# A change to a kernel

A Trainium2 kernel in raw Bass. Each change is traced through the code before it is run; then its result is given, and at the end why.

## The inputs

From the reference program:

~~~python
D_MODEL = 2048
BATCH = 1
SEQ = 256
DEPTH = 1
MEM_LEN = 256
MEM_HEADS = 4
MEM_HEAD_DIM = D_MODEL // MEM_HEADS
SC_W = D_MODEL // 4
SC_K = 3
RW_HEAD_DIM = 64
RW_W = D_MODEL // 4
RW_HEADS = RW_W // RW_HEAD_DIM
RW_LORA_W = 96
RW_LORA_A = 96
RW_LORA_G = 256
RW_DECAY_SCALE = math.exp(-0.5)
RW_LN_EPS = 64e-5
RET_HEADS = 4
RET_DK = 128
RET_DV = 2 * RET_DK
RET_CHUNK = 128
RET_LN_EPS = 1e-5
NSA_HEADS = 8
NSA_KV_HEADS = 2
NSA_DH = 64
NSA_GROUP = NSA_HEADS // NSA_KV_HEADS
CMP_LEN = 32
CMP_STRIDE = 16
CMP_HIDDEN = 256
SEL_BLOCK = 64
SEL_TOP = 16
WINDOW = 512
Q_BLOCK = 128
FFN_DIM = 5632
FFN_K = 3
ROPE_THETA = 10000.0
EPS = 1e-6
N_BRANCH = 4
SC_SIZES = (SC_W, SC_W, SC_W)
RW_SIZES = (RW_W, RW_W, RW_W, RW_LORA_W, RW_LORA_A, RW_LORA_G)
RET_SIZES = (RET_HEADS * RET_DK, RET_HEADS * RET_DK, RET_HEADS * RET_DV, RET_HEADS * RET_DV)
NSA_SIZES = (NSA_HEADS * NSA_DH,) + (NSA_KV_HEADS * NSA_DH,) * 6 + (NSA_HEADS * 3,)
GATE_SIZES = (D_MODEL,) * N_BRANCH
~~~

The reference program's inputs, by name, type and shape:

~~~text
x: float32 [1, 256, 2048]
mem: float32 [1, 256, 2048]
positions: int32 [1, 256]
ln_mix_pre: float32 [1, 2048]
ln_mix_post: float32 [1, 2048]
ln_mem_q: float32 [1, 2048]
ln_mem_kv: float32 [1, 2048]
ln_mem_post: float32 [1, 2048]
ln_ffn_pre: float32 [1, 2048]
ln_ffn_post: float32 [1, 2048]
w_in: float32 [1, 2048, 16088]
sc_conv: float32 [1, 3, 512]
rw_mu: float32 [1, 1984]
rw_w0: float32 [1, 512]
rw_w2: float32 [1, 96, 512]
rw_a0: float32 [1, 512]
rw_a2: float32 [1, 96, 512]
rw_g2: float32 [1, 256, 512]
rw_k_k: float32 [1, 512]
rw_k_a: float32 [1, 512]
rw_r_k: float32 [1, 8, 64]
rw_lnx_g: float32 [1, 512]
rw_lnx_b: float32 [1, 512]
nsa_cmp_pos: float32 [1, 2, 32, 64]
nsa_cmp_w1: float32 [1, 2, 2048, 256]
nsa_cmp_w2: float32 [1, 2, 256, 64]
w_branch: float32 [1, 2560, 2048]
w_out: float32 [1, 2048, 2048]
mem_wq: float32 [1, 2048, 2048]
mem_wkv: float32 [1, 2048, 4096]
mem_wo: float32 [1, 2048, 2048]
ffn_w_up: float32 [1, 2048, 11264]
ffn_conv_w: float32 [1, 3, 11264]
ffn_conv_b: float32 [1, 11264]
ffn_w_down: float32 [1, 5632, 2048]
~~~

## The kernel

This version passes the check below. Parts that the changes do not touch are left out, as marked.

~~~python
import math
from contextlib import ExitStack
import numpy as np
import concourse.bass as bass
from concourse import mybir
D = 2048
T = 256
P = 128
KT = D // P
MEM_HEADS, MEM_DH = 4, 512
RW_TILES, RW_CH = 4, 64
NCH = T // RW_CH
# ... lines 13 to 68 left out
    at, out = {}, 0
    for k, v in cols.items():
        at[k] = (out, v.shape[1])
# ... lines 72 to 91 left out
AT = {}
for _n, _c in enumerate(MIX):
    AT[_c] = _n
# ... lines 95 to 99 left out
SCALED = [("shift", 0), ("shift", 1), ("shift", 2), ("shift", 3), ("shift", 4), ("sc", 0), ("sc", 1), ("sc", 2), ("sc", 3),
          ("kv", 0), ("kv", 1), ("q", 0), ("rq", 0), ("rk", 0), ("rg", 0), ("rg", 1)]
SCALED = {key: n + 1 for n, key in enumerate(SCALED)}
def split_at(m, h):
    return 2 * m + h + 1 if m >= 2 else 2 * h + m + 1
M_WOUT = NMIX
M_MK = M_WOUT + KT
M_MV = M_MK + KT
M_WQ = M_MV + KT
M_WO = M_WQ + KT
M_UP = M_WO + KT
M_DOWN = M_UP + 2 * FT
QUADS = 4
M_END = M_DOWN + 11 * QUADS
FIRST = M_DOWN % 2
V_FIRST = M_MV % 2
R_WOUT = 2
R_OFF = M_WOUT - R_WOUT
PAIR_STEP = 4
R_DOWN = M_DOWN - R_OFF
PIECES = [(FIRST, 0, 1024), (FIRST, 1024, 1024), (1 - FIRST, 0, 1024), (1 - FIRST, 1024, 512), (1 - FIRST, 1536, 512)]
def program(nc, A, const_dram, decay_dram, const_at, out):
    f32, i32 = mybir.dt.float32, mybir.dt.int32
    ALU, ACT, AX = mybir.AluOpType, mybir.ActivationFunctionType, mybir.AxisListType
    MUL, ADD, SUB, MAX, MIN = ALU.mult, ALU.add, ALU.subtract, ALU.max, ALU.min
    ctx = ExitStack()
    with ctx:
        def sb(name, shape, dt=f32):
            return ctx.enter_context(nc.sbuf_tensor(name, shape, dt))
        sems = {}
        def sem(name):
            if name not in sems:
                sems[name] = ctx.enter_context(nc.semaphore(name))
            return sems[name]
# ... lines 134 to 139 left out
        small = sb("small", [P, 400])
# ... lines 141 to 149 left out
        wsplit = [partr(8192, 2, 8, P), partr(10240, 2, 8, P), partr(4096, 2, 8, P), partr(6144, 2, 8, P)]
        H = partr(12288, KT, 2 * T)
        trig = part(20480, 2, 2, T)
# ... lines 153 to 155 left out
        def cc(name):
            a, n = const_at[name]
            return cst[:, a:a + n]
# ... lines 159 to 164 left out
        bank = ctx.enter_context(nc.psum_tensor("bank", [P, 2, 512], f32))
        big = bank[:, :, 0:T]
        sm = ctx.enter_context(nc.psum_tensor("sm", [P, 6, 512], f32))
# ... lines 168 to 198 left out
        sig, cs, dW = sA[0:3]
        aa = slab(21264, 1024)
        gl, kk, tmp, bonus = sB
        Bd, Cd = sD
        Zr, Zk, Zv, Zl = [slab(4112 + 1024 * i, 1024) for i in range(4)]
# ... lines 204 to 211 left out
        hidK = small[:, 80:140].rearrange("p (k c) -> p k c", k=2)
        kc0, kcr, krt = small[:, 140:170], small[:, 170:200], small[:, 200:230]
        kcx = small[:, 230:290].rearrange("p (g h c) -> p g h c", g=2, h=2)
# ... lines 215 to 220 stand in the diff
        pcT = scr[0:64, :].rearrange("p (q t) -> p q t", q=4)
        pu = slab(19472, 768)
        pT = slab(20240, 768)
        rqk = slab(2048, 2048, T)
        rv = slab(12304, 2048).rearrange("p (s c) -> p s c", s=2)
        rg = slab(0, 2048, T)
        rt1, rt2 = slab(8208, 2048, T), slab(10256, 2048, T)
        sT = slab(14352, 1536).rearrange("p (h c) -> p h c", h=4)
        oc, osq = slab(8208, 2048, T), slab(10256, 2048, T)
        rstd4 = slab(2048, 1024, T)
        obr_rw, obr_nsa = s4(Yc), slab(4112, 1024, T)
        memn = part(12288, KT, T)
        memK = memn
        res = part(16384, KT, T)
        sq = part(20480, 2, T)
# ... lines 236 to 238 left out
        X1 = partr(22272, KT, 2 * T)
# ... lines 240 to 246 left out
        root5, eps5 = part(22016, T), part(34832, T)
        X2 = partr(35088, 20, 2 * T)
        yT = part(45328, KT, T)
# ... lines 250 to 252 left out
        def bc(ap, n):
            return ap.unsqueeze(1).to_broadcast([ap.shape[0], n, ap.shape[1]])
        def bl(ap, n):
            return ap.unsqueeze(2).to_broadcast([ap.shape[0], ap.shape[1], n])
# ... lines 257 to 259 left out
            return (sem("half_used"), 2 * (M_DOWN + 11 * quad + 10) + 2) if n else (sem("y_mm"), quad + 1)
# ... lines 261 to 265 left out
            hl, split = [sem(f"half_loaded{i}") for i in range(4)], sem("lo_done")
# ... lines 267 to 291 left out
                    sp.wait_ge(sem("rw_y_mm"), NCH)
# ... lines 293 to 306 left out
                    sp.wait_ge(sem("half_used"), 2 * (M_WOUT - 3) + 2)
                    sp.dma_start(memn, A["memT"]).then_inc(sem("mem_loaded"), 16)
                if j == 3:
                    sp.wait_ge(sem("half_used"), 2 * (M_WOUT - 3) + 2)
# ... lines 311 to 326 left out
        def _(pe):
            outd, half_used, lo_done = sem("chunk_out"), sem("half_used"), sem("lo_done")
            def columns_of(pair, s):
                return bank[:, s, :] if pair == 0 else sm[:, 2 * pair - 2 + s, :]
            def token_half(n, h, s, x, k0, dst, first, last):
                w = wsplit[(2 * n + h) % 4].rearrange("p l k c -> p l (k c)").rearrange("p l (k c) -> p l k c", c=4 * P)
                pe.wait_ge(lo_done, 2 * n + h + 1)
                for j in range(2):
                    k = k0 + 2 * h + j
                    xh, xl = x[:, k, s * P:(s + 1) * P], x[:, k, T + s * P:T + (s + 1) * P]
                    pe.matmul(dst, xh, w[:, 0, j, :], start=first and h == 0 and j == 0, stop=False,
                              skip_group_check=True)
                    pe.matmul(dst, xh, w[:, 1, j, :], start=False, stop=False, skip_group_check=True)
                    mm = pe.matmul(dst, xl, w[:, 0, j, :], start=False, stop=last and h == 1 and j == 1,
                                   skip_group_check=True)
                return mm
            def retention_values(n, step):
# ... lines 344 to 349 left out
                for h, s in order:
# ... lines 351 to 355 left out
                    elif c == 3 and h == 1:
                        mm.then_inc(sem("rv_first"), 1)
            def gate_half(n, h):
                g, i = divmod(MIX[n][1], 16)
                unit, c = divmod(i, 4)
                for s in range(2):
                    if c == 0 and h == 0:
                        if g == 0 and unit == 0:
                            pe.wait_ge(outd, M_GATES - 1 + s)
# ... lines 365 to 371 stand in the diff
                            pe.wait_ge(sem("stream_split"), g)
                    mm = token_half(n, h, s, H, 4 * c, columns_of(unit, s), c == 0, c == 3)
                mm.then_inc(half_used, 1)
# ... lines 375 to 456 left out
            def go(n, h=0):
                while at_half[0] < 2 * n + h:
                    mix_half(*divmod(at_half[0], 2))
                    at_half[0] += 1
# ... lines 461 to 464 left out
                    mm = pe.matmul(sm[:, 5, 0:T], cc("ones128"), src[:, k, :], start=k == 0, stop=k == tiles - 1)
# ... lines 466 to 508 left out
            def rw_bonus():
                pe.wait_ge(sem("rw_g_out"), 1)
                pe.wait_ge(sem("rw_ready"), 1)
                for j in range(2):
                    mm = pe.matmul(sm[:, j, :], cc("ones64"), Zr[:, j * 512:(j + 1) * 512], start=True, stop=True)
# ... lines 514 to 520 stand in the diff
            def rw_s2():
# ... lines 522 to 544 left out
            def four(base, off, fn):
# ... lines 546 to 568 left out
                four(2, 0, lambda r, i: [(G["X"][r, 4 * i + c], X04[r, i])]).then_inc(sem("rw_u_mm"), 1)
# ... lines 570 to 577 left out
                    .then_inc(sem("rw_y_mm"), 1)
# ... lines 579 to 589 left out
                pe.wait_ge(sem("scaled"), SCALED["kv", 0])
# ... lines 591 to 596 left out
                pe.wait_ge(sem("scaled"), SCALED["kv", 1])
# ... lines 598 to 632 left out
                pe.wait_ge(sem("scaled"), SCALED["q", 0])
# ... lines 634 to 658 left out
                    pe.wait_ge(sem("rw_yc"), 2)
# ... lines 660 to 671 left out
            def unit_pv(u):
# ... lines 673 to 680 left out
                for h in range(2):
# ... lines 682 to 684 left out
                    mm = pe.matmul(sm[r, 4 + q % 2, P:T], vtok[:, b, 1, 64 * g:64 * g + 64],
                                   pT[:, 512 + h * P:512 + (h + 1) * P], start=False, stop=False,
                                   skip_group_check=True)
                if b == 1:
                    mm = pe.matmul(sm[:, 4 + q % 2, 0:T], vcx[:, g, :], pcT[:, q, :], start=False, stop=True,
                                   skip_group_check=True)
                mm.then_inc(sem("nsa_pv_mm"), 1)
            def ret_rot():
                pe.wait_ge(sem("nsa_o"), 4)
                pe.wait_ge(sem("scaled"), SCALED["rk", 0])
                for j in range(4):
                    mm = pe.matmul(sm[:, j, :], cc("rot128"), rqk[:, 2 * j:2 * j + 2, :], start=True, stop=True)
                mm.then_inc(sem("ret_mm"), 1)
            def ret_scores():
                pe.wait_ge(sem("ret_vector"), 1)
                for h in range(4):
                    pe.matmul(sm[:, h, 0:T], rqk[:, 4 + h, 0:P], rqk[:, h, :], start=True, stop=True)
                    mm = pe.matmul(sm[:, h, T:T + P], rqk[:, 4 + h, P:T], rqk[:, h, P:T], start=True, stop=True)
# ... lines 703 to 708 stand in the diff
                    pe.matmul(d[:, 0:P], rv[:, 0, i * P:(i + 1) * P], sT[:, h, 0:P], start=True, stop=True)
                    pe.matmul(d[:, P:], rv[:, 0, i * P:(i + 1) * P], sT[:, h, P:T], start=True, stop=False)
                    mm = pe.matmul(d[:, P:T], rv[:, 1, i * P:(i + 1) * P], sT[:, h, T:T + P], start=False, stop=True)
                mm.then_inc(sem("ret_mm"), 1)
# ... lines 713 to 721 stand in the diff
                first_high(0, q)
                first_high(1, q)
                if q == 1:
                    first_low(0, 0).then_inc(half_used, 1)
            first_low(0, 1).then_inc(half_used, 1)
            first_low(1, 0).then_inc(half_used, 1)
            first_low(1, 1).then_inc(half_used, 1)
# ... lines 729 to 829 left out
            go(61, 1)
# ... lines 831 to 840 stand in the diff
            go(NMIX)
            prod_out = sem("prod_out")
# ... lines 843 to 859 left out
                    pe.wait_ge(sem("stream_split"), split[0])
# ... lines 861 to 863 left out
                    pe.wait_ge(sem("stream_split"), split[1])
# ... lines 865 to 900 left out
                pe.wait_ge(sem("y_acc"), value)
                pe.matmul(sm[:, 5, 0:T], cc("ones128"), acc, start=True, stop=True).then_inc(sem("norm_mm"), 1)
            nothing = lambda: None
            pe.wait_ge(sem("branch_out"), 4 * (GROUPS - 1) + 1)
            two_chunks(M_WOUT, X1, sem("stream_split"), 0, (nothing, lambda: merged_turned(GROUPS - 1)))
# ... lines 906 to 909 left out
            two_chunks(M_MK, X2, sem("stream_split"), 4, (nothing, nothing))
# ... lines 911 to 931 left out
                    mm.then_inc(sem("rv_first"), 1)
# ... lines 933 to 965 left out
            two_chunks(M_WQ, X1, sem("stream_split"), 8, (nothing, nothing))
# ... lines 967 to 976 left out
            two_chunks(M_WO, X2, sem("ma_o"), 0, (lambda: turned(3), lambda: values(3)))
            for j in range(2, 4):
                chunk(M_WO + j, one, X2)
            loop(M_WO + 4, 3, X2)
            pe.wait_ge(sem("y_acc"), 33)
# ... lines 982 to 1006 stand in the diff
                if q == 3:
# ... lines 1008 to 1011 left out
            def down_half(quad, c, h, s):
                m = M_DOWN + 11 * quad + c
                k0 = 4 * c + 2 * h
                g, k = (gA, k0) if k0 < 8 else (gB, k0 - 8)
                w = wsplit[(2 * m + h) % 4].rearrange("p l k c -> p l (k c)").rearrange("p l (k c) -> p l k c", c=4 * P)
                if quad == 0 and s == FIRST:
                    pe.wait_ge(sem("g_split"), k0 + 2)
                if c == 0 and h == 0:
                    n = 1 if s == FIRST else 2
                    if quad == 0:
                        pe.wait_ge(prod_out, R_DOWN - 2 + n)
                    else:
                        pe.wait_ge(sem("y_out"), 2 * (quad - 1) + n)
                pe.wait_ge(lo_done, 2 * m + h + 1)
                for j in range(2):
                    x = g[:, k + j, s * P:(s + 1) * P]
                    pe.matmul(bank[:, s, :], x, w[:, 0, j, :], start=k0 + j == 0, stop=False, skip_group_check=True)
                    pe.matmul(bank[:, s, :], x, w[:, 1, j, :], start=False, stop=False, skip_group_check=True)
                    mm = pe.matmul(bank[:, s, :], g[:, k + j, T + s * P:T + (s + 1) * P], w[:, 0, j, :], start=False,
                                   stop=k0 + j == FT - 1, skip_group_check=True)
                if s != FIRST:
                    mm.then_inc(half_used, 1)
                elif c == 10 and h == 1:
# ... lines 1035 to 1040 stand in the diff
                    for h, s in order:
                        down_half(quad, c, h, s)
                    if quad == 0 and c == 0:
                        for s in range(2):
# ... lines 1045 to 1050 stand in the diff
            act.sem_inc(sem("prod_out"), 2)
            act.dma_start(vec[:, :], A["vec"]).then_inc(sem("gains_loaded"), 16)
# ... lines 1053 to 1060 left out
            half_loaded, half_used = [sem(f"half_loaded{i}") for i in range(4)], sem("half_used")
            one = lambda k, v: v
            def high(m, h, at, n=8):
                act.wait_ge(half_loaded[2 * (m % 2) + h], at(8, 16 * (m // 2 + 1)))
                if m >= 2:
                    act.wait_ge(half_used, at(2, 2 * m + h - 3))
                act.activation(wsplit[(2 * m + h) % 4][:, 0, 0:n, :], raw[:, m % 2, h, 0:n, :], cp)                    .then_inc(sem("hi_done"), 1)
# ... lines 1068 to 1101 left out
            def go(n, h=0):
                while at_half[0] < 2 * n + h:
                    k, z = divmod(at_half[0], 2)
                    at_half[0] += 1
                    if z == 0:
                        if k:
                            high(k + 1, 1, one)
                    else:
                        high(k + 2, 0, one)
                        mix_cross(k)
# ... lines 1112 to 1124 left out
                act.wait_ge(sem("scaled"), SCALED["shift", 3])
# ... lines 1126 to 1141 left out
                act.wait_ge(sem("rw_cum"), 3)
# ... lines 1143 to 1164 left out
                act.wait_ge(sem("rw_y_mm"), c + 1)
# ... lines 1166 to 1170 left out
                act.wait_ge(sem("rw_yc"), 1)
                act.activation(Xm, Yc, ACT.Square).then_inc(sem("rw_ysq"), 1)
            def rw_finish2():
                act.wait_ge(sem("rw_yc"), 2)
# ... lines 1175 to 1236 left out
            def obr_high(src, n, x, name, need):
                act.wait_ge(sem(name), need)
                act.activation(X2[:, x:x + n, 0:T], src, cp).then_inc(sem("obr_high"), 1)
            def ret_o():
                act.wait_ge(sem("ret_mm"), 3)
# ... lines 1242 to 1251 stand in the diff
                act.activation(rg, rg, ACT.Silu).then_inc(sem("rg_silu"), 1)
# ... lines 1253 to 1307 left out
            rw_finish2()
# ... lines 1309 to 1315 stand in the diff
                    nsa_pcT()
                unit_pT(u)
            go(58, 1)
# ... lines 1319 to 1326 stand in the diff
            go(66, 1)
            rg_silu()
            go(67, 1)
# ... lines 1330 to 1337 stand in the diff
            go(NMIX)
            def cross_out(m, at, b):
                act.wait_ge(half_used, at(2, 2 * m + 2))
                act.activation(cross[:, b, :], bank[:, b, T:2 * T], cp).then_inc(sem("cross_out"), 1)
            high(M_WOUT + 1, 1, one)
            merged_high(GROUPS - 1)
            def position(m, at):
                high(m + 2, 0, at)
                cross_out(m, at, m % 2)
                high(m + 2, 1, at)
# ... lines 1348 to 1352 left out
                        act.wait_ge(sem("stream_split"), 4)
# ... lines 1354 to 1369 left out
                    act.wait_ge(sem("res_ready"), q + 1)
# ... lines 1371 to 1400 left out
                    act.wait_ge(sem("rv_first"), 2 + quad + 1)
# ... lines 1402 to 1404 left out
                   .then_inc(sem("prod_out"), 1 if n else 3)
# ... lines 1406 to 1427 left out
            def y_weighted(k):
                act.activation(yT[:, k, :], yT[:, k, :], cp, scale=vv("ln_mem_post", k)).then_inc(sem("y_weighted"), 1)
            for j in range(KT):
                position(M_WO + j, one)
                if j:
                    act.wait_ge(sem("y_sq"), 16 + j)
                    y_weighted(j - 1)
            act.wait_ge(sem("norm_mm"), 5)
            act.activation(root5, sm[:, 5, 0:T], ACT.Sqrt, bias=small[:, 391:392], scale=1.0 / D) \
# ... lines 1437 to 1444 stand in the diff
            def ffn_group(i, first, g, head):
                def inner_high(p):
                    act.wait_ge(sem("ffn_product"), i * PAIR_STEP + (2 * first + p + 1))
                    gt = slice(p, p + 1) if head else bass.ds(i * PAIR_STEP + p, 1)
                    act.activation(g[:, gt, 0:T], gtmp.unsqueeze(1), cp).then_inc(sem("g_high"), 1)
# ... lines 1450 to 1458 left out
                    act.activation(ub[:, p % 2, 0, :], ub[:, p % 2, 0, :], ACT.Gelu_apprx_tanh).then_inc(sem("ffn_act"), 1)
# ... lines 1460 to 1469 stand in the diff
                        act.wait_ge(sem("norm_var"), 1)
# ... lines 1471 to 1525 left out
        def _(pool):
            count = [0]
            def link(ins):
                count[0] += 1
                ins.then_inc(sem("pool_step"), 1)
                pool.wait_ge(sem("pool_step"), count[0])
# ... lines 1532 to 1538 left out
            def difference(m):
                a, b, rows, last = SHIFTS[m]
                pool.wait_ge(sem("scaled"), SCALED["shift", m])
# ... lines 1542 to 1548 left out
            pool.wait_ge(sem("rw_cum"), 1)
# ... lines 1550 to 1558 stand in the diff
            pool.memset(blk2[1][:, 960:1028].bitcast(f32), 0.0).then_inc(sem("zeroed"), 1)
            def short_conv(i):
                b, c, x, t = [scb[:, i % 2, s, :] for s in range(3)] + [sct]
                w = [vv("sc_conv", 4 * j + i) for j in range(3)]
                pool.wait_ge(sem("scaled"), SCALED["sc", i])
# ... lines 1564 to 1579 left out
            pool.tensor_copy(hidV[:, :, :, 1, :].rearrange("p k g c -> p (k g) c"),
# ... lines 1581 to 1589 stand in the diff
                    ins = pool.tensor_tensor(x[:, 0:4, :], x[:, 0:4, :], x[:, 4 * q:4 * q + 4, :], ADD)
# ... lines 1591 to 1594 left out
            def y_tile(step, i, n, value, tile):
                squares, sums = y_base[step]
                pool.wait_ge(sem("prod_out"), value)
                pool.tensor_tensor(sq[:, n % 2:n % 2 + 1, :], tile, tile, MUL).then_inc(sem("y_sq"), 1)
                pool.wait_ge(sem("y_sq"), i + (squares + n + 1))
                pool.wait_ge(sem("y_acc"), i + (sums + n + 1))
                pool.tensor_tensor(acc.unsqueeze(1), acc.unsqueeze(1), sq[:, n % 2:n % 2 + 1, :], ADD).then_inc(sem("y_acc"), 1)
            for g in range(GROUPS):
                for unit in (1, 2):
                    pool.wait_ge(sem("branch_out"), 4 * g + unit + 1)
                    ins = pool.tensor_tensor(gts[:, 0], gts[:, 0], gts[:, unit], ADD)
# ... lines 1606 to 1609 left out
            pool.memset(acc, 0.0).then_inc(sem("y_acc"), 1)
# ... lines 1611 to 1615 left out
            pool.wait_ge(sem("prod_out"), M_WO - R_OFF)
            pool.memset(acc, 0.0).then_inc(sem("y_acc"), 1)
# ... lines 1618 to 1636 left out
        def _(dve):
            count = [0]
            def link(ins):
                count[0] += 1
                ins.then_inc(sem("dve_step"), 1)
                dve.wait_ge(sem("dve_step"), count[0])
            def mark(ins, name, n):
                ins.then_inc(sem(name), 1)
                dve.wait_ge(sem(name), n)
# ... lines 1646 to 1654 left out
            def low(m, h, at, n=8):
                dve.wait_ge(sem("hi_done"), at(2, split_at(m, h)))
                w = wsplit[(2 * m + h) % 4]
                tt(w[:, 1, 0:n, :], raw[:, m % 2, h, 0:n, :], w[:, 0, 0:n, :].bitcast(f32), SUB).then_inc(sem("lo_done"), 1)
# ... lines 1659 to 1664 left out
            def evict(n):
# ... lines 1666 to 1669 left out
                if what == "cmp":
                    kv = i // 2
                    dve.wait_ge(sem("half_used"), 2 * n + 2)
                    dve.wait_ge(sem("sc_done"), 4)
                    dve.tensor_copy(hidY[kv], bank[:, (AT["cmp", 0] + kv) % 2, :])\
# ... lines 1675 to 1689 stand in the diff
                    return
# ... lines 1691 to 1710 left out
                else:
                    if i == 0:
# ... lines 1713 to 1718 stand in the diff
                dve.wait_ge(sem("half_used"), 2 * n + 2)
# ... lines 1720 to 1725 left out
            def merged_low(g):
                dve.wait_ge(sem("stream_high"), g + 1)
                tt(X1[:, 4 * g:4 * g + 4, T:2 * T], sm[:, 4:6, :].rearrange("p b (k t) -> p (b k) t", t=T),
                   X1[:, 4 * g:4 * g + 4, 0:T].bitcast(f32), SUB).then_inc(sem("stream_split"), 1)
            at_half = [0]
            def go(n, h=0):
                while at_half[0] < 2 * n + h:
                    k, z = divmod(at_half[0], 2)
                    at_half[0] += 1
                    if z == 0:
# ... lines 1736 to 1743 stand in the diff
            def x_low(q):
                for k in range(4 * q, 4 * q + 4):
                    dve.wait_ge(sem("hsplit_high"), k + 1)
                    mm = stt(H[:, k, T:2 * T], xT[:, k, :], vv("ln_mix_pre", k), H[:, k, 0:T].bitcast(f32), MUL, SUB)
                mm.then_inc(sem("hsplit_low"), 1)
            def scaled(key, last, x, n):
                dve.wait_ge(sem("chunk_out"), AT[last] + 1)
                tt(x, x, bc(rstd[0:x.shape[0], :], n), MUL).then_inc(sem("scaled"), 1)
            def scaled_shift(m):
                a, b, _, last = SHIFTS[m]
                if m == 3:
                    dve.wait_ge(sem("chunk_out"), AT[last] + 1)
                    tt(zp[0:96, 12, 1:257], zp[0:96, 12, 1:257], rstd[0:96, :], MUL)
                    tt(zp[0:120, 13, 1:257], zp[0:120, 13, 1:257], rstd[0:120, :], MUL).then_inc(sem("scaled"), 1)
                else:
                    scaled("shift", last, zp[:, a:b, 1:257], b - a)
# ... lines 1760 to 1771 stand in the diff
            link(tt(sq0[:, 0:2, :], sq0[:, 0:2, :], sq0[:, 2:4, :], ADD))
# ... lines 1773 to 1780 left out
            def reciprocals(x, i, n=1):
                for k in range(i, i + n):
                    mm = dve.reciprocal(x[:, k * T:(k + 1) * T], x[:, k * T:(k + 1) * T])
                return mm
# ... lines 1785 to 1838 left out
            mark(dve.tensor_tensor_scan(cs, seg, sig, 0.0, MUL, ADD), "rw_cum", 2)
# ... lines 1840 to 1845 left out
            go(18)
# ... lines 1847 to 1856 stand in the diff
            go(20)
            mark(dve.tensor_copy(WC.unsqueeze(2), g16(dW)[:, :, 63:64]), "rw_ready", 2)
# ... lines 1859 to 1862 left out
            def obr_low(src, n, x, need):
                dve.wait_ge(sem("obr_high"), need)
                tt(X2[:, x:x + n, T:2 * T], src, X2[:, x:x + n, 0:T].bitcast(f32), SUB) \
                    .then_inc(sem("obr_split"), 1)
# ... lines 1867 to 1918 left out
            def u_out(c):
                dve.wait_ge(sem("rw_u_mm"), c + 1)
                dve.tensor_copy(q2(U), sm[:, 2:4, 0:128]).then_inc(sem("rw_u_out"), 1)
# ... lines 1922 to 1925 left out
                dve.wait_ge(sem("rw_y_mm"), c + 1)
# ... lines 1927 to 1994 left out
            def unit_scale(u):
                q, b = divmod(u, 2)
                dve.wait_ge(sem("nsa_p"), u + 1)
                link(dve.reciprocal(uscl, usum))
                g = gtok.rearrange("p s (q h b) -> p s q h b", h=2, b=3)[:, :, q, :, b + 1]
                us = uscl.rearrange("p (s h) -> p s h", s=2)
                link(tt(us, us, g, MUL))
                p0 = pu[:, 0:256].rearrange("p (h t) -> p h t", h=2)
                p1 = pu[:, 256:768].rearrange("p (h t) -> p h t", h=2)
                tt(p0, p0, bl(uscl[:, 0:2], P), MUL)
                mark(tt(p1, p1, bl(uscl[:, 2:4], T), MUL), "nsa_p_scaled", u + 1)
# ... lines 2006 to 2030 left out
            go(33)
# ... lines 2032 to 2039 stand in the diff
            go(35)
# ... lines 2041 to 2076 left out
            def rw_output(step):
# ... lines 2078 to 2084 left out
                elif step == 2:
                    mark(tt(obr_rw, s4(Yc), s4(gl), MUL), "rw_yc", 3)
# ... lines 2087 to 2105 stand in the diff
            dve.wait_ge(sem("ret_mm"), 2)
            dve.wait_ge(sem("decay_loaded"), 16)
# ... lines 2108 to 2145 stand in the diff
            for g in range(1, GROUPS):
# ... lines 2147 to 2154 left out
            def add_cross(dst, number, b):
                dve.wait_ge(sem("cross_out"), number)
                tt(dst, bank[:, b:b + 1, 0:T], cross[:, b:b + 1, :], ADD).then_inc(sem("prod_out"), 1)
            def crossed(m):
                return m - R_OFF - 1 - (KT if m >= M_WQ else 0)
# ... lines 2160 to 2165 left out
            def position(m, at, dst):
                low(m + 2, 0, at)
                add_cross(dst, at(1, crossed(m)), m % 2)
                low(m + 2, 1, at)
# ... lines 2170 to 2225 left out
            ma_low(2)
# ... lines 2227 to 2262 stand in the diff
                def raw_out(m, s):
                    add_cross(rawu[:, s:s + 1, :], at(1, crossed(m)), s)
                def scaled(m, s):
                    dve.wait_ge(sem("prod_out"), at(1, m - R_OFF + 1))
# ... lines 2267 to 2325 left out
            def out_piece(n):
                s, a, w = PIECES[n]
                stt(yw[:, s, a:a + w], yw[:, s, a:a + w], ymean[:, s:s + 1], resT[:, s, a:a + w], MUL, ADD) \
                    .then_inc(sem("out_ready"), 1)
            for quad in range(QUADS):
                for c in range(11):
# ... lines 2332 to 2340 left out
                    if m + 2 < M_END:
                        low(m + 2, 1, one)
                    if quad == 0 and c == 0:
# ... lines 2344 to 2357 stand in the diff
    return w.reshape(k, P, w.shape[1] // m, m).transpose(2, 1, 0, 3).reshape(w.shape[1] // m, P, k * m)
# ... lines 2359 to 2423 left out
~~~

## The check

Each version is built for the chip and then run in the instruction-level simulator with its race detector on. The run must end, and the outputs must be finite and agree with the reference within bounds. A version can fail by a data race, a semaphore race, a deadlock, NaN or inf, wrong values, a read of memory that it has not written, or a refusal by the build. The simulator fills memory that was never written with NaN and refuses most reads of bytes that still belong to an earlier tile.

## Change 1, to the kernel above

~~~diff
--- before.py
+++ after.py
@@ -215,6 +215,7 @@
         cmx, csum = small[:, 290:306], small[:, 306:322]
         umax, unb, usum, uscl = [small[:, 338 + 4 * i:342 + 4 * i] for i in range(4)]
         ysum, ymean, root5c, rcol = small[:, 360:368].rearrange("p (s q) -> p s q", s=2), small[:, 368:370], small[:, 370:372], small[:, 376:378]
+        vmean = small[:, 380:388]
         mmax, mnb, msum = [small[:, 354 + 2 * i:356 + 2 * i] for i in range(3)]
         esc = slab(0, 240, 15)
         pcs = slab(256, 512, 32)
@@ -365,7 +366,7 @@
                         elif g == 0 and unit < 3:
                             pe.wait_ge(sem("ret_scalar"), 1)
                         elif g == 0:
-                            pe.wait_ge(sem("ret_vector"), 3)
+                            pe.wait_ge(sem("ret_vector"), 2)
                         else:
                             pe.wait_ge(sem("branch_out"), 4 * (g - 1) + unit + 1)
                         if g and unit == 3:
@@ -514,7 +515,7 @@
                 mm.then_inc(sem("rw_bonus_mm"), 1)
             def rw_s1():
                 pe.wait_ge(sem("rw_ready"), 2)
-                pe.wait_ge(sem("rw_bc"), 1)
+                pe.wait_ge(sem("rw_bc"), 2)
                 pe.wait_ge(sem("rw_ready"), 3)
                 per_head(lambda r, g: small_mm(0, r, g, G["B"][r, g], QR[r, g, :, :], w=128)) \
                     .then_inc(sem("rw_s_mm"), 1)
@@ -703,6 +704,7 @@
                 mm.then_inc(sem("ret_mm"), 1)
             def ret_out():
                 pe.wait_ge(sem("ret_sT"), 4)
+                pe.wait_ge(sem("rv_centred"), 1)
                 for i in range(8):
                     h = i // 2
                     d = sm[:, i // 2, i % 2 * T:i % 2 * T + T]
@@ -713,9 +715,8 @@
             def ret_sum(src, need, val, name):
                 pe.wait_ge(sem(need), val)
                 for h in range(4):
-                    for j in range(2):
-                        mm = pe.matmul(sm[:, 4 + h // 2, h % 2 * T:h % 2 * T + T], cc("ones128"), src[:, 2 * h + j, :],
-                                       start=j == 0, stop=j == 1)
+                    mm = pe.matmul(sm[:, 4 + h // 2, h % 2 * T:h % 2 * T + T], cc("ones128"), src[:, 2 * h, :],
+                                   start=True, stop=True)
                 mm.then_inc(sem(name), 1)
             for q in range(4):
                 pe.wait_ge(sem("hsplit_low"), q + 1)
@@ -831,10 +832,8 @@
             ret_scores()
             go(63)
             ret_out()
-            go(64)
-            ret_sum(oc, "ret_scalar", 1, "ret_mm")
-            go(65, 1)
-            ret_sum(osq, "ret_scalar", 2, "ret_mm")
+            go(66)
+            ret_sum(osq, "rv_mean", 2, "ret_mm")
             for g in range(1, GROUPS):
                 go(M_GATES + GROUP_CHUNKS * g + 3)
                 merged_turned(g - 1)
@@ -982,25 +981,30 @@
             pe.matmul(sm[:, 5, 0:T], cc("ones128"), acc, start=True, stop=False)
             pe.wait_ge(sem("last_sq"), 1)
             pe.matmul(sm[:, 5, 0:T], cc("ones128"), sq[:, 1, :], start=False, stop=True).then_inc(sem("norm_mm"), 1)
+            def first_up(c, k0, n):
+                m = M_UP + c
+                w = wsplit[(2 * m + k0 // 8) % 4]
+                for k in range(k0, k0 + n):
+                    pe.matmul(bank[:, m % 2, :], w[:, 0, k % 8, :], X1[:, k, :], start=k == 0, stop=False,
+                              skip_group_check=True)
+                for k in range(k0, k0 + n):
+                    mm = pe.matmul(bank[:, m % 2, T:2 * T], w[:, 1, k % 8, :], X1[:, k, 0:T], start=False,
+                                   stop=k == 15, skip_group_check=True)
+                return mm
             for q in range(4):
-                pe.wait_ge(sem("stream_split"), 12 + q + 1)
-                for c in range(2):
-                    m = M_UP + c
-                    if q == 0:
-                        pe.wait_ge(prod_out, m - R_OFF - 1)
-                    if q % 2 == 0:
-                        pe.wait_ge(lo_done, 2 * m + q // 2 + 1)
-                    w = wsplit[(2 * m + q // 2) % 4]
-                    for k in range(4 * q, 4 * q + 4):
-                        pe.matmul(bank[:, m % 2, :], w[:, 0, k % 8, :], X1[:, k, :], start=k == 0, stop=False,
-                                  skip_group_check=True)
-                    for k in range(4 * q, 4 * q + 4):
-                        mm = pe.matmul(bank[:, m % 2, T:2 * T], w[:, 1, k % 8, :], X1[:, k, 0:T], start=False,
-                                       stop=k == 15, skip_group_check=True)
-                    if q == 1 and c == 0:
-                        mm.then_inc(half_used, 1)
-                    elif q == 3:
-                        mm.then_inc(half_used, 1 + c)
+                for k0, n in ((0, 2), (2, 2)) if q == 0 else ((4 * q, 4),):
+                    pe.wait_ge(sem("stream_split"), 12 + (k0 // 2 + 1 if q == 0 else q + 2))
+                    for c in range(2):
+                        m = M_UP + c
+                        if k0 == 0:
+                            pe.wait_ge(prod_out, m - R_OFF - 1)
+                        if k0 % 8 == 0:
+                            pe.wait_ge(lo_done, 2 * m + q // 2 + 1)
+                        mm = first_up(c, k0, n)
+                        if q == 1 and c == 0:
+                            mm.then_inc(half_used, 1)
+                        elif q == 3:
+                            mm.then_inc(half_used, 1 + c)
                 pe.wait_ge(sem("res_sq"), 9 + q)
                 for k in range(4 * q, 4 * q + 4):
                     mm = pe.matmul(sm[:, 5, 0:T], cc("ones128"), msq[:, k, :], start=k == 0, stop=k == 15)
@@ -1035,6 +1039,8 @@
                     mm.then_inc(sem("y_mm"), 1)
             for quad in range(QUADS):
                 for c in range(11):
+                    if quad == QUADS - 1 and c >= 9:
+                        continue
                     order = [(0, FIRST), (0, 1 - FIRST), (1, FIRST), (1, 1 - FIRST)]
                     if c in (0, 10):
                         order = [(0, FIRST), (1, FIRST), (0, 1 - FIRST), (1, 1 - FIRST)]
@@ -1045,6 +1051,10 @@
                             mm = pe.matmul(sm[:, 5, s * P:s * P + 64], root5[:, s * P:(s + 1) * P], cc("ident")[:, 0:64],
                                            start=True, stop=True)
                         mm.then_inc(sem("res_T_mm"), 1)
+            for s in (FIRST, 1 - FIRST):
+                for c in (9, 10):
+                    for h in range(2):
+                        down_half(QUADS - 1, c, h, s)
         @block.scalar
         def _(act):
             outd = sem("chunk_out")
@@ -1242,10 +1252,10 @@
                 act.activation(oc.rearrange("p i t -> p (i t)"), sm[:, 0:4, :].rearrange("p b t -> p (b t)"), cp) \
                    .then_inc(sem("ret_scalar"), 1)
             def ret_sq():
-                act.wait_ge(sem("ret_vector"), 2)
+                act.wait_ge(sem("ret_scalar"), 1)
                 act.activation(osq, oc, ACT.Square).then_inc(sem("ret_scalar"), 1)
             def ret_std():
-                act.wait_ge(sem("ret_vector"), 3)
+                act.wait_ge(sem("ret_vector"), 2)
                 act.activation(rstd4, rstd4, ACT.Sqrt).then_inc(sem("ret_scalar"), 1)
             def rg_silu():
                 act.wait_ge(sem("scaled"), SCALED["rg", 1])
@@ -1309,7 +1319,7 @@
             go(45)
             nsa_cmp_exp()
             for u in range(8):
-                go(46 + (3 * u + 1) // 2, 1 - u % 2)
+                go(46 + 3 * u // 2, u % 2)
                 unit_exp(u)
                 go(47 + 3 * u // 2, u % 2)
                 if u == 0:
@@ -1319,8 +1329,9 @@
             unit_o(3)
             go(63, 1)
             ret_o()
+            go(64, 1)
+            ret_sq()
             go(65)
-            ret_sq()
             obr_high(obr_sc, 4, 8, "ret_sT", 4)
             go(66)
             ret_std()
@@ -1330,8 +1341,8 @@
             obr_high(obr_rw, 4, 12, "rw_yc", 3)
             go(68, 1)
             obr_high(obr_nsa, 4, 16, "nsa_o", 4)
-            go(69, 1)
-            obr_high(oc, 8, 0, "ret_vector", 4)
+            go(76)
+            obr_high(oc, 8, 0, "ret_vector", 3)
             for g in range(1, GROUPS):
                 go(M_GATES + GROUP_CHUNKS * g + 3, 1)
                 merged_high(g - 1)
@@ -1437,8 +1448,9 @@
                .then_inc(sem("norm_std"), 1)
             y_weighted(KT - 1)
             for q in range(4):
-                act.wait_ge(sem("res_ready"), 4 + q + 1)
                 for k in range(4 * q, 4 * q + 4):
+                    if k < 4 and k % 2 == 0 or k % 4 == 0:
+                        act.wait_ge(sem("res_ready"), 4 + (k // 2 + 1 if k < 4 else q + 2))
                     act.activation(X1[:, k, 0:T], res[:, k, :], cp, scale=vv("ln_ffn_pre", k)).then_inc(sem("res_high"), 1)
                 act.activation(msq[:, 4 * q:4 * q + 4, :], res[:, 4 * q:4 * q + 4, :], ACT.Square).then_inc(sem("res_sq"), 1)
             w2, b0 = VEC_AT["ffn_conv_w"][0] + 176, VEC_AT["ffn_conv_b"][0]
@@ -1460,10 +1472,15 @@
                 for p in range(PAIR_STEP):
                     m = M_UP + 4 * first + 2 * p
                     high(m + 2, 0, at)
-                    if p:
+                    if head and p == 1:
+                        cross_out(m, at, 0)
+                        high(m + 2, 1, at)
                         inner_high(p - 1)
-                    cross_out(m, at, 0)
-                    high(m + 2, 1, at)
+                    else:
+                        if p:
+                            inner_high(p - 1)
+                        cross_out(m, at, 0)
+                        high(m + 2, 1, at)
                     if head and p == 0:
                         cross_out(m + 1, at, 1)
                         high(m + 3, 0, at)
@@ -1550,9 +1567,7 @@
             pool.wait_ge(sem("rw_sigmoids"), 1)
             link(pool.tensor_tensor(Bd, kk, aa, MUL))
             pool.wait_ge(sem("rw_exps"), 2)
-            pool.tensor_tensor(Bd, Bd, cs, MUL)
-            pool.wait_ge(sem("rw_cum"), 4)
-            pool.tensor_tensor(Cd, Zk, cs, MUL).then_inc(sem("rw_bc"), 1)
+            pool.tensor_tensor(Bd, Bd, cs, MUL).then_inc(sem("rw_bc"), 1)
             pool.wait_ge(sem("rw_g_mm"), 1)
             pool.memset(kx, 0.0).then_inc(sem("zeroed"), 1)
             pool.wait_ge(sem("trig_arg"), 1)
@@ -1581,9 +1596,9 @@
                              hidV[:, :, :, 0, :].rearrange("p k g c -> p (k g) c")).then_inc(sem("nsa_hidV"), 1)
             pool.wait_ge(sem("rw_x_ready"), 6)
             pool.memset(pcs, 0.0).then_inc(sem("pcs_zeroed"), 1)
-            pool.wait_ge(sem("scaled"), SCALED["rk", 0])
-            pool.wait_ge(sem("rw_yc"), 3)
-            pool.tensor_tensor(rt1, rqk, bc(trig[:, 0, 0, :], 8), MUL).then_inc(sem("ret_cos"), 1)
+            pool.wait_ge(sem("rv_mean"), 1)
+            heads = rv.rearrange("p s (h c) -> p (s h) c", c=2 * P)
+            pool.tensor_tensor(heads, heads, bl(vmean, 2 * P), ADD).then_inc(sem("rv_centred"), 1)
             def sum_quarters(x, need, first, done):
                 for q in range(1, 4):
                     pool.wait_ge(sem(need), first + q)
@@ -1675,15 +1690,9 @@
                         .then_inc(sem("chunk_out"), 1 if kv else 3)
                     return
                 if what == "rv":
-                    if i == 3:
-                        dve.wait_ge(sem("rw_y_mm"), NCH)
-                    for s in range(2):
-                        if s == 0:
-                            dve.wait_ge(sem("rv_first"), i // 4 + 1)
-                        else:
-                            dve.wait_ge(sem("half_used"), 2 * n + 2)
-                        ts(rv[:, s, i // 4 * 512:i // 4 * 512 + 512], bank[:, s, :], rcol[:, s:s + 1], None, MUL) \
-                            .then_inc(sem("chunk_out"), 1 if s else 3)
+                    dve.wait_ge(sem("half_used"), 2 * n + 2)
+                    ts(rv[:, 1, i // 4 * 512:i // 4 * 512 + 512], bank[:, 1, :], rcol[:, 1:2], None, MUL) \
+                        .then_inc(sem("chunk_out"), 1)
                     return
                 if what == "br":
                     branch_product(n)
@@ -1713,6 +1722,12 @@
                         dve.wait_ge(sem("nsa_cmpT_mm"), 1)
                     d = rg[:, i, :]
                 tt(d[0:rows], s[0:rows], c[0:rows], ADD).then_inc(sem("chunk_out"), 1)
+            def first_values(quad):
+                if quad == 0:
+                    dve.wait_ge(sem("rw_y_mm"), NCH)
+                dve.wait_ge(sem("rv_first"), quad + 1)
+                ts(rv[:, 0, quad * 512:quad * 512 + 512], bank[:, 0, :], rcol[:, 0:1], None, MUL) \
+                    .then_inc(sem("chunk_out"), 3)
             def branch_product(n):
                 g, b = divmod(MIX[n][1], 5)
                 unit = BRANCH_OF[b]
@@ -1736,8 +1751,14 @@
                         if k:
                             low(k + 1, 1, one)
                     else:
-                        low(k + 2, 0, one)
-                        evict(k)
+                        if k == AT["rv", 3]:
+                            evict(k)
+                            low(k + 2, 0, one)
+                        else:
+                            if k == AT["rv", 7]:
+                                first_values(1)
+                            low(k + 2, 0, one)
+                            evict(k)
             def added(q):
                 dve.wait_ge(sem("x_sq"), q + 1)
                 link(tt(sq0[:, 0:4, :], sq0[:, 0:4, :], sq0[:, 4 * q:4 * q + 4, :], ADD))
@@ -1760,12 +1781,12 @@
             dve.wait_ge(sem("gains_loaded"), 16)
             x_low(0)
             low(0, 0, one)
-            low(1, 0, one)
             x_low(1)
             x_low(2)
+            low(1, 0, one)
+            x_low(3)
             low(0, 1, one)
             low(1, 1, one)
-            x_low(3)
             go(2)
             for q in range(1, 4):
                 added(q)
@@ -1847,10 +1868,10 @@
             mark(stt(Zk, tmp, 1.0, Zk, ADD, MUL), "rw_cum", 4)
             go(18, 1)
             dve.wait_ge(sem("rw_exps"), 2)
+            tt(Cd, Zk, cs, MUL).then_inc(sem("rw_bc"), 1)
             tt(QR[:, :, 0, :], g16(kk), g16(sig), MUL)
             go(19)
             link(tt(QR[:, :, 1, :], g16(Zr), g16(dW), MUL))
-            go(19, 1)
             for i in range(4):
                 mm = stt(s4(Zr)[:, i, :], s4(Zr)[:, i, :], vv("rw_r_k", i), s4(Zk)[:, i, :], MUL, MUL)
             mark(mm, "rw_ready", 1)
@@ -2032,8 +2053,8 @@
             blk_low(0)
             nsa_blocks(1)
             go(34)
+            u_out(0)
             scaled("kv", ("kv", 5), kvr[:, 2:6, :], 4)
-            u_out(0)
             blk_low(1)
             go(34, 1)
             state(0)
@@ -2087,19 +2108,30 @@
                     dve.sem_inc(sem("branches"), 1)
             for u in range(8):
                 go(46 + 3 * u // 2, u % 2)
+                if u == 5:
+                    first_values(0)
                 unit_max(u)
+                unit_scale(u)
                 go(46 + (3 * u + 1) // 2, 1 - u % 2)
-                unit_scale(u)
                 rw_output(u)
                 if u == 4:
                     scaled("rq", ("rq", 3), rqk[:, 0:4, :], 4)
                 elif u == 6:
                     scaled("rk", ("rk", 3), rqk[:, 4:8, :], 4)
+            go(58, 1)
+            dve.wait_ge(sem("chunk_out"), AT["rv", 7] + 1)
+            heads = rv.rearrange("p s (h c) -> p (s h) c", c=2 * P)
+            link(dve.tensor_reduce(vmean, heads, AX.X, ADD))
+            ts(vmean, vmean, -1.0 / 256, None, MUL).then_inc(sem("rv_mean"), 1)
+            go(59)
+            dve.wait_ge(sem("scaled"), SCALED["rk", 0])
+            tt(rt1[:, 0:4, :], rqk[:, 0:4, :], bc(trig[:, 0, 0, :], 4), MUL)
+            go(59, 1)
+            link(tt(rt1[:, 4:8, :], rqk[:, 4:8, :], bc(trig[:, 0, 0, :], 4), MUL))
             go(60)
             dve.wait_ge(sem("ret_mm"), 1)
             link(tt(rt2, sm[:, 0:4, :].rearrange("p b (i t) -> p (b i) t", t=T), bc(trig[:, 0, 1, :], 8), MUL))
             go(60, 1)
-            dve.wait_ge(sem("ret_cos"), 1)
             mark(tt(rqk, rt1, rt2, ADD), "ret_vector", 1)
             go(62)
             scaled("rg", ("rg", 3), rg[:, 0:4, :], 4)
@@ -2108,38 +2140,40 @@
             for h in range(4):
                 tt(sT[:, h, :], sm[:, h, 0:384], decay[:, h, :], MUL).then_inc(sem("ret_sT"), 1)
             go(64, 1)
-            dve.wait_ge(sem("ret_mm"), 4)
             o2 = oc.rearrange("p (h j) t -> p h j t", j=2)
             four = sm[:, 4:6, :].rearrange("p b (i t) -> p (b i) t", t=T)
-            for j in range(2):
-                mm = stt(o2[:, :, j, :], four, -1.0 / 256, o2[:, :, j, :], MUL, ADD)
-            mark(mm, "ret_vector", 2)
+            go(65)
+            dve.wait_ge(sem("ret_scalar"), 2)
+            q2 = osq.rearrange("p (h j) t -> p h j t", j=2)
+            tt(q2[:, :, 0, :], q2[:, :, 0, :], q2[:, :, 1, :], ADD).then_inc(sem("rv_mean"), 1)
             go(66)
             scaled("rg", ("rg", 7), rg[:, 4:8, :], 4)
-            dve.wait_ge(sem("ret_mm"), 5)
-            mark(ts(rstd4, four, 1.0 / 256, 1e-5, MUL, ADD), "ret_vector", 3)
+            go(66, 1)
+            dve.wait_ge(sem("ret_mm"), 4)
+            mark(ts(rstd4, four, 1.0 / 256, 1e-5, MUL, ADD), "ret_vector", 2)
+            flat4 = rstd4.rearrange("p h t -> p (h t)")
+            for i in range(4):
+                go(67 + i)
+                if i == 0:
+                    dve.wait_ge(sem("ret_scalar"), 3)
+                mm = reciprocals(flat4, i)
+            link(mm)
+            go(71)
             obr_low(obr_sc, 4, 8, 1)
-            go(66, 1)
-            dve.wait_ge(sem("ret_scalar"), 3)
-            flat4 = rstd4.rearrange("p h t -> p (h t)")
-            reciprocals(flat4, 0)
-            go(67)
-            reciprocals(flat4, 1)
-            go(67, 1)
-            reciprocals(flat4, 2)
-            go(68)
-            link(reciprocals(flat4, 3))
-            obr_low(obr_rw, 4, 12, 2)
-            go(68, 1)
             for j in range(2):
+                go(72 + j)
                 mm = tt(o2[:, :, j, :], o2[:, :, j, :], rstd4, MUL)
             link(mm)
-            go(69)
             dve.wait_ge(sem("rg_silu"), 1)
-            mark(tt(oc, oc, rg, MUL), "ret_vector", 4)
-            go(69, 1)
+            for i in range(2):
+                go(74 + i)
+                mm = tt(oc[:, 4 * i:4 * i + 4, :], oc[:, 4 * i:4 * i + 4, :], rg[:, 4 * i:4 * i + 4, :], MUL)
+            mark(mm, "ret_vector", 3)
+            go(76)
+            obr_low(obr_rw, 4, 12, 2)
+            go(77)
             obr_low(obr_nsa, 4, 16, 3)
-            go(70, 1)
+            go(78)
             obr_low(oc, 8, 0, 4)
             dve.wait_ge(sem("nsa_o"), 4)
             dve.sem_inc(sem("branches"), 2)
@@ -2227,36 +2261,42 @@
             softmax(3)
             ma_low(3)
             for j in range(KT):
-                position(M_WO + j, one, yT[:, j:j + 1, :])
-                if j == KT - 1:
-                    dve.wait_ge(sem("prod_out"), M_WO + j - R_OFF + 1)
-                    dve.wait_ge(sem("y_acc"), 32)
-                    tt(sq[:, 1:2, :], yT[:, j:j + 1, :], yT[:, j:j + 1, :], MUL).then_inc(sem("last_sq"), 1)
-            def res_rooted(q):
-                link(tt(res[:, 4 * q:4 * q + 4, :], res[:, 4 * q:4 * q + 4, :], bc(root5, 4), MUL))
-            def res_summed(q):
-                dve.wait_ge(sem("y_weighted"), 4 * q + 4)
-                mark(tt(res[:, 4 * q:4 * q + 4, :], res[:, 4 * q:4 * q + 4, :], yT[:, 4 * q:4 * q + 4, :], ADD),
-                     "res_ready", 4 + q + 1)
-            def res_low(q):
-                for k in range(4 * q, 4 * q + 4):
+                if j < KT - 1:
+                    position(M_WO + j, one, yT[:, j:j + 1, :])
+                    continue
+                low(M_WO + j + 2, 0, one)
+                add_cross(yT[:, j:j + 1, :], one(1, crossed(M_WO + j)), (M_WO + j) % 2)
+                dve.wait_ge(sem("prod_out"), M_WO + j - R_OFF + 1)
+                dve.wait_ge(sem("y_acc"), 32)
+                tt(sq[:, 1:2, :], yT[:, j:j + 1, :], yT[:, j:j + 1, :], MUL).then_inc(sem("last_sq"), 1)
+                low(M_WO + j + 2, 1, one)
+            def res_rooted(k, n=4):
+                link(tt(res[:, k:k + n, :], res[:, k:k + n, :], bc(root5, n), MUL))
+            def res_summed(k, n, count):
+                dve.wait_ge(sem("y_weighted"), k + n)
+                mark(tt(res[:, k:k + n, :], res[:, k:k + n, :], yT[:, k:k + n, :], ADD), "res_ready", 4 + count)
+            def res_low(k, n=4):
+                for k in range(k, k + n):
                     dve.wait_ge(sem("res_high"), k + 1)
                     mm = stt(X1[:, k, T:2 * T], res[:, k, :], vv("ln_ffn_pre", k), X1[:, k, 0:T].bitcast(f32), MUL, SUB)
                 mm.then_inc(sem("stream_split"), 1)
             dve.wait_ge(sem("norm_std"), 5)
-            res_rooted(0)
-            res_summed(0)
-            res_low(0)
-            res_rooted(1)
-            res_summed(1)
-            res_rooted(2)
-            res_low(1)
-            res_summed(2)
-            res_rooted(3)
-            res_low(2)
-            res_summed(3)
+            res_rooted(0, 2)
+            res_summed(0, 2, 1)
+            res_rooted(2, 2)
+            res_low(0, 2)
+            res_summed(2, 2, 2)
+            res_rooted(4)
+            res_low(2, 2)
+            res_summed(4, 4, 3)
+            res_rooted(8)
+            res_low(4)
+            res_summed(8, 4, 4)
+            res_rooted(12)
+            res_low(8)
+            res_summed(12, 4, 5)
             link(stt(eps5, root5, EPS, root5, MUL, MUL))
-            res_low(3)
+            res_low(12)
             w0, w1 = [VEC_AT["ffn_conv_w"][0] + 88 * j for j in range(2)]
             def ffn_group(i, first, head):
                 at = lambda k, v: i * (2 * PAIR_STEP * k) + v
@@ -2344,14 +2384,15 @@
                         dve.wait_ge(sem("res_T_mm"), 1)
                         dve.reciprocal(root5c, sm[:, 5, 0:2 * P].rearrange("p (s t) -> p s t", s=2)[:, :, 0]) \
                             .then_inc(sem("norm_var"), 1)
-                    if quad == 0 and 1 <= c < 6:
-                        for n in range(3 * c - 3, min(3 * c + (c == 5), 16)):
+                    if quad == 0 and 1 <= c < 9:
+                        for n in range(2 * c - 2, 2 * c):
                             residual_turned(n)
             y_factor(0)
             dve.wait_ge(sem("res_T"), 8)
             out_piece(0)
+            out_piece(1)
             y_factor(1)
-            for n in range(1, len(PIECES)):
+            for n in range(2, len(PIECES)):
                 out_piece(n)
 def tiles(w, m=P):
     k = w.shape[0] // P
~~~

### Trace

1. Hunks in diff order.
- `vmean = small[:, 380:388]` is a new view of SBUF.
- `gate_half` unit 3 of group 0 waits `ret_vector` 2 instead of 3.
- `rw_s1` waits `rw_bc` 2 instead of 1.
- `ret_out` gains a wait on `rv_centred` 1.
- `ret_sum` does one matmul per head over `src[:, 2 * h, :]`.
- PE drops the `oc` sum. It runs `ret_sum(osq, "rv_mean", 2, "ret_mm")` after `go(66)`.
- The first up-projection splits quarter 0 in two, and `stream_split` counts shift by one.
- The last down quad reorders chunks 9 and 10 by half.
- ACT: `ret_sq` waits `ret_scalar` 1, `ret_std` waits `ret_vector` 2, `go` points move, and `oc` waits `ret_vector` 3.
- ACT: `res_ready` counts shift, and `ffn_group` swaps `inner_high` for p = 1 in the head.
- Pool: `Cd` and `rt1` leave; the centring of `rv` arrives.
- DVE: `first_values`, the `go` order, `x_low` order, `Cd`, `u_out` order, `unit_scale` order, the `vmean` reduction, `rt1`, the retention norm, the residual split and the output pieces.

2. `vmean` spans columns 380 to 387. The neighbours printed are `rcol` at 376:378 and the eps column at 391. No printed view overlaps. Its first write is `dve.tensor_reduce(vmean, heads, AX.X, ADD)`, with `heads` as [128, 8, 256] and output [128, 8]. Shapes agree.

3. Does `rw_bc` 2 mean both products? Pool increments once with `Bd`, DVE once with `Cd`. The single printed wait needs the total of 2, so either order is accepted. `Cd` reads `Zk` after the `rw_cum` 4 mark and `cs` after `rw_exps` 2, the same inputs as before.

4. Is the centring right arithmetically? `ret_out` multiplies `rv[:, s, i*P:(i+1)*P]` with h = i // 2, so each head owns 256 columns. Subtracting each token's mean over those columns removes the mean of the output over the same columns, since the product is linear in the values. `ts(vmean, vmean, -1.0 / 256, ...)` gives the negative mean and Pool adds it. `rv_mean` 1 orders Pool after DVE; `rv_centred` 1 orders PE after Pool.

5. `first_values(0)` at u = 5 follows `go(46 + 15 // 2, 1)` = `go(53, 1)`. The `scaled("rg", ("rg", 7), ...)` after `go(66)` and the `AT["rv", 7] + 1` wait after `go(58, 1)` fit rv 7 at chunk 57 and rv 3 at 53. Half index 106 (k = 53, z = 0) is done; index 107 evicts 53. `rv_first` 1 needs chunk 53's second half split, which is `low(53, 1)` at index 104, already issued. `chunk_out` then gains 3 and later 1, the former total and order. The `rw_y_mm` wait travels with it. The PE interleaving there is left out; nothing printed contradicts the move.

6. Retention semaphore counts. `ret_mm`: rot 1, scores 2, out 3, the only remaining sum 4. `ret_scalar`: `ret_o` 1, `ret_sq` 2, `ret_std` 3. `ret_vector`: rotation 1, `rstd4` variance 2, final product 3. Waits of 4, 3, 2 and 3 match these totals. Totals say nothing yet about the place of each wait among the weight-split instructions.

7. So the `go` positions are traced on ACT and DVE. ACT's tail reads, with the undisturbed lines in place: `ret_sq()`, `go(65)`, `obr_high(obr_sc, ...)`, `go(66)`, `ret_std()`, `go(66, 1)`, `rg_silu()`. ACT's `go(66)` runs half indices below 132. Index 131 is k = 65, z = 1, which issues `high(67, 0, one)`. Index 132 is k = 66, z = 0, which issues `high(k + 1, 1, one)` = `high(67, 1)`. That index belongs to `go(66, 1)`, after `ret_std()`.

8. DVE's tail is now `go(66)`, `scaled("rg", ("rg", 7), ...)`, `go(66, 1)`, `dve.wait_ge(sem("ret_mm"), 4)`, `mark(ts(rstd4, ...), "ret_vector", 2)`. The new `go(66, 1)` runs index 132: `low(k + 1, 1, one)` = `low(67, 1)`. It begins with `dve.wait_ge(sem("hi_done"), at(2, split_at(m, h)))`, and `split_at(67, 1)` = 2·67 + 1 + 1 = 136.

9. What can `hi_done` reach while ACT sits in `ret_std`? The four halves of chunks 0 and 1 give 4. Index 1 issues `high(2, 0)` as number 5, which equals `split_at(2, 0)` = 5. Index 2 issues `high(2, 1)` as 6, equal to `split_at(2, 1)`. Index i therefore makes i + 4. Index 131 gives 135; index 132 gives 136. Only `high` is shown incrementing it, and the exact equality leaves no spare count.

10. Does ACT truly stop there? `ret_std` is `act.wait_ge(sem("ret_vector"), 2)`. The second `ret_vector` increment is DVE's `mark` on `rstd4`, issued after `go(66, 1)`. DVE waits for 136, ACT holds at 135 waiting for `ret_vector` 2. Each queue runs its program in order, so neither wait can be passed. In the old text the variance mark stood directly after `go(66)` and before `go(66, 1)`, so the ring was open. PE cannot help: its `ret_sum` reaches `ret_mm` 4 after `go(66)`, but DVE is blocked before that wait.

11. Could an earlier wait keep this point from being reached? PE's `ret_sum` needs `rv_mean` 2, given by DVE after `go(65)` and `ret_scalar` 2. ACT gives that after `go(64, 1)`. DVE's `go(65)` needs up to `low(66, 0)` (index 129), whose `high(66, 0)` ACT issues in its own `go(65)`, right after `ret_sq`. These close, so all engines arrive.

12. Remaining places. The split residual yields `stream_split` 13, 14, 15, 16, 17 against waits 12 + 1, 12 + 2, 12 + 3, 12 + 4, 12 + 5; they agree. `res_ready` goes 5 to 9, and ACT waits 5, 6, 7, 8, 9. The last quad order keeps chunk 9 then 10 within each half of tokens, and `half_used` still counts four there. DVE's `q2 = osq.rearrange(...)` reuses the name called as `q2(U)` in `u_out`. The helper's definition is left out, so whether the call then meets an unbound name is not settled by printed lines.

13. Weighing. The ACT and DVE ring at `ret_std` and `go(66, 1)` is fixed by program order and holds on every schedule. The `q2` name is only possible, since its definition is unseen. The forecast is a hang, with ACT waiting for `ret_vector` 2 and DVE waiting for `hi_done` 136.

Verdict before the run: it deadlocks (chance of passing: 4 in 100).

### Result

The version deadlocked.

~~~text
DeadlockException: Deadlock detected!
simulate(): machine quiescent with 44 timeline(s) still parked — deadlock:
  core 0 I-12338: parked on SemWait { wait: SyncWait { sync_type: semaphore, id: 184, ant_name: Some("ret_vector"), wait_mode: sem_ge_imm, wait_value: Some(2), wait_reg: None }, receive_overhead_ns: 8 }
  core 0 I-14564: parked on SemWait { wait: SyncWait { sync_type: semaphore, id: 191, ant_name: Some("branch_out"), wait_mode: sem_ge_imm, wait_value: Some(2), wait_reg: None }, receive_overhead_ns: 35 }
  core 0 I-15832: parked on SemWait { wait: SyncWait { sync_type: semaphore, id: 121, ant_name: Some("hi_done"), wait_mode: sem_ge_imm, wait_value: Some(136), wait_reg: None }, receive_overhead_ns: 7 }
  core 0 I-374: parked on SemWait { wait: SyncWait { sync_type: semaphore, id: 105, ant_name: Some("lo_done"), wait_mode: sem_ge_imm, wait_value: Some(136), wait_reg: None }, receive_overhead_ns: 0 }
  core 0 I-4896: parked on SemWait { wait: SyncWait { sync_type: semaphore, id: 105, ant_name: Some("lo_done"), wait_mode: sem_ge_imm, wait_value: Some(136), wait_reg: None }, receive_overhead_ns: 29 }
[cut]
~~~

## Trying a fix

Steps 8 to 10 found this ring: I-12338 is ACT's `ret_vector` 2 wait in `ret_std`, and I-15832 is DVE's `hi_done` 136 wait in the added `go(66, 1)`. Issuing `high(67, 1)` before `ret_std` keeps DVE's new place. The message is cut.

~~~diff
--- before.py
+++ after.py
@@ -1335,6 +1335,6 @@
             obr_high(obr_sc, 4, 8, "ret_sT", 4)
             go(66)
+            go(66, 1)
             ret_std()
-            go(66, 1)
             rg_silu()
             go(67, 1)
~~~

`high(67, 1)` needs `half_used` 132, which PE reaches in `go(66)` before its sum. It brings `hi_done` to 136, so DVE passes `low(67, 1)`, takes `ret_mm` 4 and marks `ret_vector` 2. No total changes, and `ret_std` still precedes `rg_silu`. The build succeeded, so the `q2` name is no fault. The risk is a later fault hidden behind this one: the head order of `inner_high`, or the moved branch splits, whose partners are partly left out. Chance of passing: 85 in 100.

The patched version passed the check.

The pass confirms that the ring is gone and that no second fault shows; the patched version was not run on a chip. The swap cures the fault and adds no wait. It gives up only `ret_std` ahead of `high(67, 1)` on ACT and keeps all of the change. Putting DVE's `go(66, 1)` behind the `mark` would also open this ring. The head order of `inner_high` was tested only as part of the whole.

## Why change 1 failed

The rule comes from the code: two in-order instruction streams whose waits form a cycle never move again. Before the change the Vector queue had the variance `mark` before its `go(66, 1)`, so the Activation queue could leave `ret_std` first and issue the high half afterwards. A chip would be harmed too: the Trainium skill's page on debugging hangs names an unsatisfiable set of semaphore waits as a cause (not run).

The trace in hindsight. The forecast was right, by the true cause, and steps 8 to 10 decided it. Recounted, 135 after index 131 holds.

One wording in step 10 is false: the old mark "stood directly after `go(66)`". The `rg` scaling and a wait on `ret_mm` 5 stood between; the mark still preceded `go(66, 1)`.

Step 5 inferred the chunk numbers 53 and 57 from the places of printed calls and waits, because the tables that fix them are left out. Step 12's doubt about `q2` is settled: the patched version keeps that line and passes, and the failing one was built and reached the simulator.

To carry over. When a change moves a `go` step across a mark in one queue, compare the highest count its split waits for with what the partner queue issues before its own wait on that mark.
